# A change to a kernel

A Trainium2 kernel in raw Bass. Each change is traced through the code before it is run; then its result is given, and at the end why.

## The inputs

From the reference program:

~~~python
D_MODEL = 1024
BATCH = 1
SEQ = 256
DEPTH = 2
N_MIXERS = 2
N_A_LAYERS = (DEPTH + 1) // 2
N_B_LAYERS = DEPTH // 2
EPS = 1e-6
D_FF = ((8 * D_MODEL // 3 + 127) // 128) * 128
A_DK = 128
A_DV = 128
A_HEADS = D_MODEL // A_DK
A_CONV = 4
A_CHUNK = 64
B_HD = 64
B_HEADS = D_MODEL // B_HD
B_KV_HEADS = 4
B_WINDOW = 128
B_BLOCK = 128
DEPTH_2 = 1
HEAD_DIM = 64
ATTN_Q_HEADS = D_MODEL // (2 * HEAD_DIM)
ATTN_KV_HEADS = ATTN_Q_HEADS // 4
ATTN_GROUP = ATTN_Q_HEADS // ATTN_KV_HEADS
ATTN_WIDTH = ATTN_Q_HEADS * HEAD_DIM
KV_WIDTH = ATTN_KV_HEADS * HEAD_DIM
WINDOW = 128
BLOCK = 128
ROPE_THETA = 500000.0
ROT_DIM = HEAD_DIM // 4
RWKV_HEADS = D_MODEL // (2 * HEAD_DIM)
RWKV_WIDTH = RWKV_HEADS * HEAD_DIM
DECAY_RANK = 64
ICLR_RANK = 64
GATE_RANK = 128
N_BRANCH = 2
D_FF_2 = 4 * D_MODEL
PLE_DIM = 256
NORM_EPS = 1e-6
GN_EPS = 64e-5
O_Q = 0
O_K = O_Q + ATTN_WIDTH
O_V = O_K + KV_WIDTH
O_RWKV = O_V + KV_WIDTH
O_GATE = O_RWKV + RWKV_COLS
_drawn_inputs = setup_inputs
def setup_inputs(seed=0):
    out = dict(first_inputs(seed))
    for name, value in second_inputs(seed + 1).items():
        if name != "x":
            out[name + "_2"] = value
    return out
def setup_inputs(seed=0):
    import zlib
    import numpy as np
    out = dict(_drawn_inputs(seed))
    spreads = {}
    factors = {'ffn1_norm': 3.741,
     'ffn2_norm': 4.946,
     'a_out_norm': 4.998,
     'b_sinks': 8.577,
     'q_norm_2': 8.0,
     'k_norm_2': 8.0,
     'sink_2': 8.0,
     'w2_2': 4.435,
     'k_k_2': 4.038,
     'k_a_2': 3.266,
     'lnx_w_2': 3.857,
     'lnx_b_2': 8.0,
     'norm_ple_2': 26.328,
     'b_b_in': 6.519,
     'b_b_out': 6.877}
    for name, (base, spread) in spreads.items():
        noise = np.random.default_rng([zlib.crc32(name.encode()), seed]).standard_normal(out[name].shape)
        drawn = base * np.exp(spread * noise) if base else spread * noise
        out[name] = __import__('jax').numpy.asarray(drawn.astype(out[name].dtype))
    for name, factor in factors.items():
        out[name] = (out[name] * factor).astype(out[name].dtype)
    return out
~~~

## The kernel

This version passes the check below. Parts that the changes do not touch are left out, as marked.

~~~python
import numpy as np
import concourse.bass as bass
from concourse import mybir
F32 = mybir.dt.float32
F32R = mybir.dt.float32r
U32 = mybir.dt.uint32
ALU = mybir.AluOpType
ACT = mybir.ActivationFunctionType
AX = mybir.AxisListType
P = 128
T = 256
NB = T // P
D = 1024
KD = D // P
# ... lines 15 to 21 left out
LN_EXP = "natural_log_exp_and_others"
# ... lines 23 to 28 left out
CONST_PARTS = [
# ... lines 30 to 33 left out
def _places(parts):
    where, cols = {}, 0
# ... lines 36 to 39 left out
CONST_AT, CONST_COLS = _places(CONST_PARTS)
MASK_AT, MASK_COLS = _places(MASK_PARTS)
def constants():
# ... lines 43 to 59 left out
        for half in (0, 8):
# ... lines 61 to 63 left out
    up, upi, lo, loi = p < f, p <= f, p > f, p >= f
# ... lines 65 to 83 left out
ROWS_A = {}
ROWS_B = {}
def _rows():
    at = 0
# ... lines 88 to 90 left out
        ROWS_A[name] = (at, n)
        at += n
    n_a = at
    at = 0
    for name, n in (("a_w_conv", 96), ("w0_2", 8), ("a0_2", 8), ("r_k_2", 8), ("a_out_norm", 1),
                    ("q_norm_2", 1), ("k_norm_2", 1), ("k_k_2", 4)):
        ROWS_B[name] = (at, n)
        at += n
    return n_a, at
N_ROWS_A, N_ROWS_B = _rows()
JOBS = [("gu0", "narrow", 11), ("down0", "wide", 11), ("a_in", "narrow", 8), ("a_out", "wide", 4),
# ... lines 102 to 112 left out
IN_DMAS = 34
class Map:
    def __init__(self, nc, at, end):
        self.nc, self.at, self.end = nc, at, end
    def take(self, name, shape, dt=F32):
        n = 1
        for x in shape[1:]:
            n *= x
        n *= 1 if dt == mybir.dt.uint8 else 4
        t = self.nc.alloc_sbuf_tensor_at(name, list(shape), dt, offset=self.at)
        self.at += -(-n // 32) * 32
        assert self.at <= self.end, (name, self.at, self.end)
        return t
# ... lines 126 to 132 left out
def repeat(eng, n, body, chain=None, links=0):
# ... lines 134 to 143 left out
    if chain:
        assert chain.n - start == links, (chain.n - start, links)
# ... lines 146 to 149 left out
def build(nc, A, out, stop=None):
# ... lines 151 to 155 left out
    xT = fixed.take("xT", [P, KD, T])
    cst = fixed.take("cst", [P, CONST_COLS])
    msk = fixed.take("msk", [P, MASK_COLS], mybir.dt.uint8)
    cols = fixed.take("cols", [P, 2 * P])
    bcast = fixed.take("bcast", [P, 40])
    p_hi = fixed.take("p_hi", [P, 2, T], F32R)
    p_lo = fixed.take("p_lo", [P, 2, T], F32R)
    ba_raw = fixed.take("ba_raw", [P, KD, 16])
    small = fixed.take("small", [P, 64])
    scratch_at = fixed.at
    sq = fixed.take("sq", [P, KD, T])
    rstd = fixed.take("rstd", [P, T])
    full3 = fixed.take("full3", [P, 3, 2, T])
    h_at = fixed.at
    h_hi = fixed.take("h_hi", [P, KD, T], F32R)
    h_lo = fixed.take("h_lo", [P, KD, T], F32R)
    arena = fixed.at
    end = 229344
    m = Map(nc, arena, end)
    g_hi = m.take("g_hi", [P, NF, T], F32R)
    g_lo = m.take("g_lo", [P, NF, T], F32R)
# ... lines 177 to 186 stand in the diff
        a, b = CONST_AT[name]
        return cst[:, a:b]
    def mask8(name):
        a, b = MASK_AT[name]
        return msk[:, a:b]
    def column(name, i=0):
        if name in ROWS_A:
            return cols[:, ROWS_A[name][0] + i:ROWS_A[name][0] + i + 1]
        return cols[:, P + ROWS_B[name][0] + i:P + ROWS_B[name][0] + i + 1]
    ident = constant("ident")
    ones = constant("ones")
    ones_head = constant("ones_head")
    eps_col = cst[:, CONST_AT["tiny"][0]:CONST_AT["tiny"][0] + 1]
    one_col = cst[:, CONST_AT["tiny"][0] + 3:CONST_AT["tiny"][0] + 4]
    D_ps = nc.alloc_psum_tensor("dense_ps", [P, 4, 512], F32)
    M_ps = nc.alloc_psum_tensor("mixer_ps", [P, 4, 512], F32)
# ... lines 203 to 207 left out
    def alone(eng):
        eng.nop().then_inc(sem("passed"), 1)
# ... lines 210 to 214 left out
    dense_drained = sem("dense_drained")
# ... lines 216 to 221 left out
    h_ready = sem("h_ready")
    h_rounded, cols_ready = sem("h_rounded"), sem("cols_ready")
    act_ready = sem("act_ready")
    g_ready = sem("g_ready")
    x_loaded, const_loaded, in_loaded = sem("x_loaded"), sem("const_loaded"), sem("in_loaded")
# ... lines 227 to 245 left out
    pieces_of = {n: 2 * c if k == "narrow" else c for n, k, c in JOBS}
# ... lines 247 to 253 left out
    BEFORE = {"mixer_a": "down0", "ffn1": "a_out", "ffn2": "down1", "mixer_b": "down2", "ffn3": "b_out",
# ... lines 255 to 263 left out
    x_ready = sem("x_ready")
# ... lines 265 to 271 left out
    def wait_half(eng, job, e):
        if e == 0:
            eng.wait_ge(half_filled, wide_jobs.index(job) + 1)
        else:
            eng.wait_ge(piece_used, PIECE_OF[job] + pieces_of[job])
# ... lines 277 to 292 left out
    m.at = per_group
    o_hi = m.take("o_hi", [P, 8, T], F32R)
    o_lo = m.take("o_lo", [P, 8, T], F32R)
    m.at = per_group
# ... lines 297 to 307 left out
    at = m.at
    inv = m.take("inv_a", [P, 8, P])
    m.at = at
    g_upto = m.take("g_upto", [P, 8, P])
    at = m.at
    inv_t = m.take("inv_t_a", [P, 8, P])
    m.at = at
    v_now = m.take("v_now", [P, HG, T])
    at = m.at
    ly = m.take("ly_a", [P, 8, P])
    m.at = at
    dec_strict = m.take("dec_strict", [P, 8, P])
    m.at = at
    rest = m.take("rest_a", [P, HG, P])
    m.at = at + 8 * P * 4
# ... lines 323 to 358 left out
    def inverse_pe(pe, nt_of, x, xt, y, ready, batch, last, beside=lambda lv: None):
        low, up = slice(64, P), slice(0, 64)
# ... lines 361 to 394 left out
    def inverse_act(act, y, batch, beside=lambda lv: None):
        beside(0)
        for lv in range(1, LEVELS):
            for half in range(2):
                act.wait_ge(y_mm, 14 * batch + 2 * lv + half + 1)
                act.activation(y[:, 4 * half:4 * half + 4, :], banks(half, 1), ACT.Copy).then_inc(y_kept, 1)
            beside(lv)
    def inverse_dve(dve, nt_of, x, xt, batch, last, beside=lambda lv: None):
# ... lines 403 to 429 left out
    def mixer_a_pe(pe, run_narrow, wide):
# ... lines 431 to 444 left out
        pe.wait_ge(dense_drained, 2 + FILL_OF["a_in"] + COUNT_OF["a_in"])
# ... lines 446 to 508 left out
    def mixer_a_act(act, link, narrow, splits):
# ... lines 510 to 534 left out
        act.activation(ba_fm[:, :], M_ps[0:16, 0, 0:T], ACT.Copy).then_inc(ba_kept, 1)
# ... lines 536 to 546 left out
        def group(g):
# ... lines 548 to 551 left out
            act.activation(v_now[:, :, :], qkv[:, bass.ds(4 * g + 16, 4), :], ACT.Copy).then_inc(a_vnow, 1)
# ... lines 553 to 557 left out
            act.activation(k_tok[:, :, :], banks(0, 2), ACT.Copy).then_inc(a_ktok, 1)
# ... lines 559 to 563 left out
            act.activation(state[:, :, :], banks(1, 1), ACT.Copy).then_inc(a_state, 1)
# ... lines 565 to 574 left out
    def mixer_a_pool(pool):
        def group(g):
# ... lines 577 to 579 left out
            pool.tensor_copy(inv_t[:, :, :], over_mid(ident, 8)).then_inc(a_init, 1)
# ... lines 581 to 589 left out
    def mixer_a_dve(dve, link, narrow, splits, split_act):
# ... lines 591 to 593 left out
        split_act(ba_raw[:, :, :], ba_hi[:, :, 0:16], ba_lo[:, :, 0:16]).then_inc(ba_ready, 1)
        def conv(c, q):
# ... lines 596 to 604 left out
            last.then_inc(dense_drained, 1)
            dve.wait_ge(dense_drained, 2 + f0 + c + 1)
            dve.nop().then_inc(a_conv, 1)
        narrow("a_in", conv, 2, 0, 6)
        def z(c, q):
            dve.wait_ge(a_z, c + 1)
            zc = z_gate[:, 4 * c:4 * c + 4, :]
            dve.tensor_scalar(zc, zc, column("a_out_norm"), None, ALU.mult).then_inc(dense_drained, 1)
# ... lines 613 to 629 left out
        dve.nop().then_inc(a_gate[5], 1)
        dve.nop().then_inc(a_free, 1)
# ... lines 632 to 681 left out
        for half in range(2):
            k4 = slice(4 * half, 4 * half + 4)
            split_act(qkv[:, 16 + 4 * half:20 + 4 * half, :], o_hi[:, k4, :], o_lo[:, k4, :]).then_inc(a_osplit, 2)
# ... lines 685 to 746 left out
    def att_act(act, groups, small_, buf, base):
# ... lines 748 to 756 left out
        for n, g in enumerate(groups):
# ... lines 758 to 761 left out
            act.activation(buf["p_t"][:, n % 2, :, keep, :],
                           D_ps[:, 0:2, :].rearrange("p b (t k q) -> p (b t) k q", t=2, k=NB)[:, :, keep, :],
                           ACT.Copy).then_inc(att_ptkept, 1)
    def att_dve(dve, link, groups, small_, buf, sink, o_hi_, o_lo_, split_act, base):
# ... lines 766 to 774 left out
        def kept(n):
# ... lines 776 to 779 left out
            split_act(o_, o_hi_[:, k2, t_], o_lo_[:, k2, t_]).then_inc(att_out, 1)
# ... lines 781 to 825 left out
    def mixer_b_dve(dve, link, narrow, splits, split_act, before_norm, by_rms):
        f0 = FILL_OF["b_in"]
        def body(c, q):
            ps = D_ps[:, 2 * ((f0 + q) % 2):2 * ((f0 + q) % 2) + 2, :].rearrange("p a (k t) -> p (a k) t", t=T)
            dve.tensor_tensor(qkv_b[:, 4 * c:4 * c + 4, :], ps, by_rms(4), ALU.mult).then_inc(dense_drained, 1)
            dve.wait_ge(dense_drained, 2 + f0 + c + 1)
# ... lines 832 to 842 left out
        for e in range(2):
# ... lines 844 to 848 left out
            last.then_inc(dense_drained, 1)
# ... lines 850 to 859 left out
    at = m.at
# ... lines 861 to 863 left out
    m.at = at
    buf_c = att_buffers(m, "c")
    m.at = at2
    small_r = m.take("small_r", [P, 64])
    at = m.at
# ... lines 869 to 878 left out
    m.at = at
# ... lines 880 to 948 left out
    def load_lora(act):
        act.wait_ge(x_ready, 2)
        act.dma_start(lora[0:64, :, :], A["w2_2"][0].rearrange("d r c -> r d c")).then_inc(lora_loaded, 16)
        act.dma_start(lora[64:128, :, :], A["a2_2"][0].rearrange("d r c -> r d c")).then_inc(lora_loaded, 16)
        act.dma_start(g2w[:, :], A["g2_2"][0]).then_inc(lora_loaded, 16)
    def hybrid_pe(pe, run_narrow, wide):
        run_narrow("in2")
        pe.wait_ge(dense_drained, 2 + FILL_OF["in2"] + COUNT_OF["in2"])
# ... lines 957 to 1139 left out
    def hybrid_pool(pool):
        pool.wait_ge(x_ready, 2)
# ... lines 1142 to 1144 left out
        pool.wait_ge(dense_drained, 2 + FILL_OF["in2"] + 5)
# ... lines 1146 to 1151 left out
        pool.tensor_copy(xt_raw[:, :, :], over_mid(ident, 8)).then_inc(r_init, 1)
        pool.wait_ge(r_free, 1)
        pool.tensor_copy(x_r[:, :, :], over_mid(ident, 8))
        pool.tensor_copy(xt_r[:, :, :], over_mid(ident, 8)).then_inc(r_init, 1)
    def hybrid_act(act, link, narrow, splits):
# ... lines 1157 to 1161 left out
        def gates_(c, q):
            act.wait_ge(dense_drained, 2 + f0 + 5 + c + 1)
# ... lines 1164 to 1191 left out
        act.activation(gg[:, :, :], M_ps[:, 0:2, :].rearrange("p b (k t) -> p (b k) t", t=T), ACT.Copy).then_inc(c_g, 1)
# ... lines 1193 to 1203 left out
        def key_root(i):
            act.wait_ge(r_ssm, i + 1)
            link(act.activation(kk_rs[:, :], kk_rs[:, :], ACT.Ln, scale=2.0 ** 24))
            act.activation(kk_rs[:, :], kk_rs[:, :], ACT.Exp, scale=-0.5,
                           bias=cst[:, CONST_AT["tiny"][0] + 2:CONST_AT["tiny"][0] + 3]).then_inc(r_rk, 1)
# ... lines 1209 to 1215 left out
        def turned(i):
            act.wait_ge(r_vturn, i + 1)
            act.activation(v_tok_r[:, :, :], D_ps[:, 2, 0:T].rearrange("p (b i) -> p b i", i=P),
                           ACT.Copy).then_inc(r_vtok, 1)
            act.wait_ge(r_bkt, i + 1)
            act.activation(bk_tok[:, :, :, :], D_ps[:, 3, :].rearrange("p (d x i) -> p d x i", d=2, x=2),
                           ACT.Copy).then_inc(r_bktok, 1)
# ... lines 1223 to 1251 left out
        def apply(i):
            for phase in range(2):
                act.wait_ge(r_w, 2 * i + phase + 1)
                act.activation(w_sys[:, :, :], banks(0, 1), ACT.Copy).then_inc(r_wk, 1)
            if i and i + 1 < RT:
                act.activation(XT_R[(i + 1) % 2][:, :, :], over_mid(ident, 8), ACT.Copy).then_inc(r_init, 1)
            act.wait_ge(r_y, i + 1)
            act.activation(y_n(i), D_ps[:, 1, 0:T], ACT.Copy).then_inc(r_yk, 1)
# ... lines 1260 to 1269 left out
    def hybrid_dve(dve, link, narrow, splits, split_act, by_rms):
        f0 = FILL_OF["in2"]
        def keep(c, q):
            ps = D_ps[:, 2 * ((f0 + q) % 2):2 * ((f0 + q) % 2) + 2, :].rearrange("p a (k t) -> p (a k) t", t=T)
            if c == 0:
                dve.tensor_tensor(qk[:, 0:4, :], ps, by_rms(4), ALU.mult).then_inc(dense_drained, 1)
            elif c == 1:
                dve.tensor_tensor(qk[:, 4, :], ps[:, 0, :], rstd[:, :], ALU.mult)
                dve.tensor_tensor(v_c[:, 0, :], ps[:, 1, :], rstd[:, :], ALU.mult)
                dve.tensor_tensor(zp[:, 0:2, 1:T + 1], ps[:, 2:4, :], by_rms(2), ALU.mult).then_inc(dense_drained, 1)
            else:
                dve.tensor_tensor(zp[:, 4 * c - 6:4 * c - 2, 1:T + 1], ps, by_rms(4),
                                  ALU.mult).then_inc(dense_drained, 1)
# ... lines 1283 to 1285 left out
        def gates_(c):
            ps = D_ps[:, 2 * ((f0 + 5 + c) % 2):2 * ((f0 + 5 + c) % 2) + 2, :].rearrange("p a (k t) -> p (a k) t", t=T)
            dve.tensor_tensor(gts[:, 4 * c:4 * c + 4, :], ps, by_rms(4), ALU.mult).then_inc(dense_drained, 1)
# ... lines 1289 to 1326 left out
        dve.tensor_scalar(small_r[:, 40:44], cols[:, k_a:k_a + 4], -1.0, 1.0, ALU.mult, ALU.add).then_inc(r_free, 1)
# ... lines 1328 to 1480 left out
        for k in range(2):
            k2 = slice(2 * k, 2 * k + 2)
            split_act(zs[:, k2, :], rw_hi[:, k2, :], rw_lo[:, k2, :]).then_inc(r_split, 1)
        dve.wait_ge(r_split, 2)
        splits(2)
        for job, which in (("up_attn", 0), ("up_rwkv", 1)):
            f0 = FILL_OF[job]
            dst = merged if which == 0 else branch
            for e in range(2):
                wait_half(dve, job, e)
                ps = D_ps[:, 2 * ((f0 + e) % 2):2 * ((f0 + e) % 2) + 2, :].rearrange("p a (k t) -> p (a k) t", t=T)
                k4 = slice(4 * e, 4 * e + 4)
                dve.tensor_tensor(dst[:, k4, :], ps, gts[:, 8 * which + 4 * e:8 * which + 4 * e + 4, :],
                                  ALU.mult).then_inc(dense_drained, 1)
            splits(2 if which == 0 else 0)
        dve.wait_ge(dense_drained, 2 + FILL_OF["up_rwkv"] + 2)
        for k in range(4):
            k2 = slice(2 * k, 2 * k + 2)
            link(dve.tensor_tensor(merged[:, k2, :], merged[:, k2, :], branch[:, k2, :], ALU.add))
            split_act(merged[:, k2, :], mg_hi[:, k2, :], mg_lo[:, k2, :]).then_inc(m_ready, 1)
# ... lines 1501 to 1508 left out
    def ple_dve(dve, link, splits, norm):
        f0 = FILL_OF["ple"]
        for e in range(2):
            wait_half(dve, "ple", e)
            ps = D_ps[:, 2 * ((f0 + e) % 2):2 * ((f0 + e) % 2) + 2, :].rearrange("p a (k t) -> p (a k) t", t=T)
            dve.tensor_copy(ple_out[:, 4 * e:4 * e + 4, :], ps).then_inc(dense_drained, 1)
        norm("ple")
        splits(4)
        for e in range(2):
# ... lines 1518 to 1520 left out
            dve.tensor_tensor(xT[:, k4, :], xT[:, k4, :], ple_gate[:, k4, :], ALU.add).then_inc(x_final, 1)
    with nc.Block() as block:
        @block.sync
        def _(sp):
            def load_piece(p, src0, src1, turn=0):
                slot = p % RAW_SLOTS
                if p >= RAW_SLOTS:
                    sp.wait_ge(lo_ready, p - RAW_SLOTS + 1 + RAW_SLOTS * turn)
# ... lines 1529 to 1538 left out
                sp.dma_start(d0, src0).then_inc(raw_loaded[slot], 16)
                sp.dma_start(d1, src1).then_inc(raw_loaded[slot], 16)
            def load_gated(job):
                name, layer = gated[job]
                w = A[name][layer].rearrange("(k p) (s n) -> p k s n", p=P, s=2)
                p0 = PIECE_OF[job]
                def chunk(c, j, turn):
                    for r in range(2):
                        cols_ = w[:, 4 * r:4 * r + 4, :, bass.ds(c * 2 * P, 2 * P)]
                        load_piece(p0 + 2 * j + r, cols_[:, :, 0, :], cols_[:, :, 1, :], turn)
# ... lines 1549 to 1555 stand in the diff
                def turn(t):
                    chunk(2 * t + 2 * first, 2 * first, t)
                    chunk(2 * t + 2 * first + 1, 2 * first + 1, t)
                repeat(sp, whole, turn)
                for c in range(2 * (whole + first), n):
                    chunk(c, c, 0)
            def load_narrow(job):
                w = A[others[job]][0].rearrange("(k p) n -> p k n", p=P)
                p0, n = PIECE_OF[job], COUNT_OF[job]
# ... lines 1565 to 1571 left out
                repeat(sp, n // 2, turn)
                for c in range(n // 2 * 2, n):
                    chunk(c, c, 0)
            def load_wide(job):
                name, layer = downs.get(job) or (others[job], 0)
                w = A[name][layer].rearrange("(k p) n -> k p n", p=P)
                p0, n = PIECE_OF[job], COUNT_OF[job]
                def turn(t):
                    for r in range(4):
                        k = 2 * r + 8 * t
                        load_piece(p0 + r, w[bass.ds(k, 1)].rearrange("a p n -> (a p) n"),
                                   w[bass.ds(k + 1, 1)].rearrange("a p n -> (a p) n"), t)
# ... lines 1584 to 1596 stand in the diff
                        for c in range(2):
                            for s in range(2):
                                sp.dma_start(rows[at + 4 * c:at + 4 * c + 4, which, 64 * s:64 * s + 64],
                                             v[c, s]).then_inc(in_loaded, 16)
                                count += 1
                        sp.dma_start(rows[at + 8:at + 12, which, :],
                                     A[name][0, 1024:1536].rearrange("(r e) -> r e", e=P)).then_inc(in_loaded, 16)
                        count += 1
                        continue
                    if name in ("q_norm_2", "k_norm_2"):
                        for s in range(2):
                            sp.dma_start(rows[at:at + 1, which, 64 * s:64 * s + 64], A[name]).then_inc(in_loaded, 16)
                            count += 1
                        continue
                    ap = A[name]
                    names = "abcd"[:len(ap.shape)]
                    flat = ap if len(ap.shape) == 1 else ap.rearrange(
                        " ".join(names) + " -> (" + " ".join(names) + ")")
# ... lines 1615 to 1634 stand in the diff
                        sp.wait_ge(r_y, RT - 1)
                    {"gu": load_gated}.get(j[:2], load_wide if kind_of[j] == "wide" else load_narrow)(j)
            sp.wait_ge(out_kept, NB)
            for b in range(NB):
                sp.dma_start(out[0, b * P:(b + 1) * P, :], y_tok[:, b, :]).then_inc(out_stored, 16)
            sp.wait_ge(out_stored, 16 * NB)
        @block.tensor
        def _(pe):
# ... lines 1643 to 1646 left out
            def narrow(job):
                p0, f0 = PIECE_OF[job], FILL_OF[job]
                h0 = h_before(stage_of[job])
                def chunk(j, turn, first=False):
                    pair = (f0 + j) % 2
                    pe.wait_ge(dense_drained, f0 + j + 1 + 2 * turn)
                    for r in range(2):
                        p = p0 + 2 * j + r
                        pe.wait_ge(lo_ready, p + 1 + 4 * turn)
                        for k in range(4):
                            kt = 4 * r + k
                            if first and kt == KD - 1 and stage_of[job] in LATE_SCALE:
                                norm(stage_of[job])
                            if first and kt % 2 == 0:
                                pe.wait_ge(h_ready, h0 + kt // 2 + 1)
                            for nt in range(4):
                                def part(w):
                                    return w[:, p % 2, 512 * k + P * nt:512 * k + P * nt + P]
                                o = D_ps[:, 2 * pair + nt // 2, T * (nt % 2):T * (nt % 2) + T]
                                last = three(o, part(w_hi), part(w_lo), h_hi[:, kt, :], h_lo[:, kt, :],
                                             start=kt == 0 and nt % 2 == 0, stop=kt == KD - 1 and nt % 2 == 1)
                        if r == 0:
# ... lines 1669 to 1679 stand in the diff
                    chunk(done + 1, t)
                repeat(pe, (n - done) // 2, turn)
                for c in range(done + (n - done) // 2 * 2, n):
                    chunk(c, 0)
            def wide(job, mh, ml, ready=None, beside=lambda r: None):
                p0, f0, n = PIECE_OF[job], FILL_OF[job], COUNT_OF[job]
                pe.wait_ge(dense_drained, f0 + 2)
                for r in range(n):
# ... lines 1688 to 1701 left out
                                     mh[:, kt, :], ml[:, kt, :],
                                     start=kt == 0 and nt % 2 == 0, stop=kt == 2 * n - 1 and nt % 2 == 1)
                        if final and k == 1 and nt == 3:
                            last.then_inc(half_filled, 1)
# ... lines 1706 to 1734 stand in the diff
                elif s == "mixer_b":
                    mixer_b_pe(pe, run_narrow, wide)
                elif s == "hybrid":
                    hybrid_pe(pe, run_narrow, wide)
                elif s == "ple":
                    wide("ple", p_hi, p_lo)
                    norm(s)
                    wide("ple_gate", h_hi, h_lo, (h_ready, h_before("ple")))
            pe.wait_ge(x_final, 2)
            for b in range(NB):
                for k in range(KD):
                    last = pe.transpose(M_ps[:, (k // 4) + 2 * b, P * (k % 4):P * (k % 4) + P],
                                        xT[:, k, P * b:P * b + P], ident)
# ... lines 1748 to 1754 stand in the diff
                    pool.wait_ge(sq_ready, 2 * n + half + 1)
                    k = 4 * half
                    pool.tensor_tensor(sq[:, k:k + 2, :], sq[:, k:k + 2, :], sq[:, k + 2:k + 4, :],
                                       ALU.add).then_inc(sq_folded, 1)
# ... lines 1759 to 1763 left out
                pool.nop().then_inc(sq_folded, 1)
                if s == "ffn0":
                    pool.wait_ge(mask_loaded, 16)
                    pool.tensor_copy(msk[:, :], mask_f32[:, :]).then_inc(mask_kept, 1)
                elif s == "mixer_a":
# ... lines 1769 to 1772 left out
        def _(act):
            link = Chain(act, sem("act_chain"))
            ahead = [0]
            def split_hi(turn=0, q=0):
# ... lines 1777 to 1782 left out
                if p in HEAD_PIECES:
                    assert isinstance(turn, int)
                    for k in range(4):
                        last = act.activation(as_heads(w_hi, p % 2, k), by_heads(raw, p % RAW_SLOTS, k), ACT.Copy)
                    last.then_inc(hi_ready, 1)
                    return
                act.activation(w_hi[:, p % 2, :], raw[:, p % RAW_SLOTS, :], ACT.Copy).then_inc(hi_ready, 1)
            def splits(n):
                n = min(n, n_pieces - ahead[0])
                def turn(t):
                    for q in range(4):
                        split_hi(t, q)
                repeat(act, n // 4, turn)
                ahead[0] += n // 4 * 4
                for _ in range(n % 4):
                    split_hi()
                    ahead[0] += 1
            def narrow(job, body, links=0, first=0, n=None, close=True):
                n, p0 = n or COUNT_OF[job], PIECE_OF[job] + 2 * first
                if stage_of[job] in LATE_SCALE:
# ... lines 1803 to 1832 left out
                    body(n - 1, (n - 1) % 2)
                    split_hi(0, 1)
                    ahead[0] += 2
            def norm(stage):
# ... lines 1837 to 1844 stand in the diff
                for half in range(2):
                    if fill is None:
                        act.wait_ge(x_ready, x_ready_at(stage))
                    else:
# ... lines 1849 to 1872 stand in the diff
                    up, down = jobs_of[s]
                    f0 = FILL_OF[up]
                    def body(c, q):
                        act.wait_ge(gate_scaled, chunk_of[up] + c + 1)
                        act.activation(act2[:, q, :, :], act2[:, q, :, :], ACT.Silu).then_inc(act_ready, 1)
                    def body_relu(c, q):
                        act.wait_ge(dense_drained, 2 + f0 + c)
# ... lines 1880 to 1884 left out
                    if up == "ff1":
                        narrow(up, body_relu, 0, 0, 6, False)
                        for c in (6, 7):
                            narrow(up, lambda _c, _q: body_relu(c, c % 2), 0, c, 1, c == 7)
                    else:
                        narrow(up, body)
                    splits(pieces_of[down] - 1)
                elif s == "mixer_a":
                    mixer_a_act(act, link, narrow, splits)
                elif s == "mixer_b":
                    mixer_b_act(act, link, narrow, splits)
                elif s == "hybrid":
                    hybrid_act(act, link, narrow, splits)
                elif s == "ple":
                    ple_act(act, link, splits)
            for b in range(NB):
                act.wait_ge(out_turned, b + 1)
                act.activation(y_tok[:, b, :], M_ps[:, 2 * b:2 * b + 2, :].rearrange("p a n -> p (a n)"),
                               ACT.Copy).then_inc(out_kept, 1)
        @block.vector
        def _(dve):
# ... lines 1906 to 1920 left out
            def splits(n):
                n = min(n, n_pieces - ahead[0])
                def turn(t):
                    for q in range(4):
                        split_lo(t, q)
                repeat(dve, n // 4, turn)
                ahead[0] += n // 4 * 4
                for _ in range(n % 4):
                    split_lo()
                    ahead[0] += 1
# ... lines 1931 to 1966 left out
            def split_act(full, hi, lo):
                link(dve.tensor_copy(hi, full))
                return dve.tensor_tensor(lo, full, hi.bitcast(F32), ALU.subtract)
            def times_w(stage, halves=(0, 1)):
                name, c0 = NORM_COL[stage]
                turn_ = [st for st in STAGES if st in LATE_SCALE].index(stage)
                for j in [2 * e + i for e in halves for i in range(2)]:
# ... lines 1974 to 1977 left out
                    last.then_inc(h_ready, 1)
            def norm(stage, to_h=True):
# ... lines 1980 to 1986 left out
                if not to_h:
                    for k in range(KD):
                        last = dve.scalar_tensor_tensor(out=xT[:, k, :], in0=xT[:, k, :], scalar=column(name, c0 + k),
                                                        in1=rstd[:, :], op0=ALU.mult, op1=ALU.mult)
                    last.then_inc(x_ready, 1)
                    dve.wait_ge(x_ready, x_ready_at("hybrid"))
                    return
                for j in range(6):
                    last = None
                    if j >= 2:
                        i = j - 2
                        dve.tensor_tensor(h_lo[:, 2 * i:2 * i + 2, :], full3[:, i % 3, :, :],
                                          h_hi[:, 2 * i:2 * i + 2, :].bitcast(F32),
                                          ALU.subtract).then_inc(h_ready, 1)
                    if j < 4:
                        for k in (2 * j, 2 * j + 1):
                            last = dve.scalar_tensor_tensor(out=full3[:, j % 3, k % 2, :], in0=xT[:, k, :],
                                                            scalar=column(name, c0 + k), in1=rstd[:, :],
                                                            op0=ALU.mult, op1=ALU.mult)
                    if 1 <= j < 5:
                        i = j - 1
                        last = dve.tensor_copy(h_hi[:, 2 * i:2 * i + 2, :], full3[:, i % 3, :, :])
                    if last is not None:
                        link(last)
            def before_norm(stage, e):
                dve.wait_ge(dense_drained, 2 + fill_before(stage) + e + 1)
                times_w(stage, (e,))
            def next_stage(s):
                return STAGES[STAGES.index(s) + 1]
            def residual(job, scale):
                f0 = FILL_OF[job]
                for e in range(2):
                    pair = 2 * ((f0 + e) % 2)
                    wait_half(dve, job, e)
                    x2 = xT[:, 4 * e:4 * e + 4, :].rearrange("p k t -> p (k t)")
                    dve.scalar_tensor_tensor(out=x2, in0=D_ps[:, pair:pair + 2, :].rearrange("p a n -> p (a n)"),
                                             scalar=scale, in1=x2, op0=ALU.mult, op1=ALU.add).then_inc(dense_drained, 1)
                    if e:
                        splits(1)
                    if next_stage(stage_of[job]) in LATE_SCALE:
                        before_norm(next_stage(stage_of[job]), e)
# ... lines 2028 to 2048 stand in the diff
                if s != "ple":
                    norm(s, s != "final_norm")
                if s == "mixer_a":
                    dve.wait_ge(mask_kept, 1)
                if s in ("ffn0", "ffn1", "ffn2", "ffn3", "ffn4"):
                    up, down = jobs_of[s]
                    f0, c0 = FILL_OF[up], chunk_of[up]
                    def body(c, q):
# ... lines 2057 to 2059 left out
                        dve.tensor_tensor(full2[:, q, :, :], upper, by_rms(2), ALU.mult).then_inc(dense_drained, 1)
                        dve.wait_ge(dense_drained, 2 + f0 + c + 1)
                        dve.wait_ge(act_ready, chunk_of[up] + c + 1)
                        link(dve.tensor_tensor(full2[:, q, :, :], act2[:, q, :, :], full2[:, q, :, :], ALU.mult))
                        k = bass.ds(2 * c, 2)
                        split_act(full2[:, q, :, :], g_hi[:, k, :], g_lo[:, k, :]).then_inc(g_ready, 1)
                    def body_square(c, q):
                        for b in range(2):
                            dve.wait_ge(act_ready, chunk_of[up] + 2 * c + b + 1)
                            link(dve.tensor_tensor(full2[:, b, :, :], act2[:, b, :, :], by_rms(2), ALU.mult))
                            ins = dve.tensor_tensor(full2[:, b, :, :], full2[:, b, :, :], full2[:, b, :, :], ALU.mult)
                            if b:
                                ins.then_inc(dense_drained, 1)
                                dve.wait_ge(dense_drained, 2 + f0 + c + 1)
                            else:
                                link(ins)
                            k = bass.ds(4 * c + 2 * b, 2)
                            split_act(full2[:, b, :, :], g_hi[:, k, :], g_lo[:, k, :]).then_inc(g_ready, 1)
                    if up == "ff1":
                        narrow(up, body_square, 5, 0, 6, False)
                        for c in (6, 7):
# ... lines 2081 to 2087 stand in the diff
                    residual("a_out", 1.0)
                elif s == "mixer_b":
                    mixer_b_dve(dve, link, narrow, splits, split_act, before_norm, by_rms)
                elif s == "hybrid":
                    hybrid_dve(dve, link, narrow, splits, split_act, by_rms)
                    residual("out2", 1.0)
                elif s == "ple":
                    ple_dve(dve, link, splits, norm)
            if STAGES[-2] != "ple":
                dve.wait_ge(dense_drained, 2 + FILL_OF[jobs[-1]] + 2)
                dve.nop().then_inc(x_final, 2)
_INS = ["x", "ffn1_norm", "ffn1_w_gu", "ffn1_w_down", "mix_norm", "ffn2_norm", "ffn2_w_gu", "ffn2_w_down",
        "a_w_in", "a_w_conv", "a_A_log", "a_dt_bias", "a_out_norm", "a_w_out", "b_w_in", "b_b_in", "b_sinks",
        "b_w_out", "b_b_out", "final_norm", "p_2", "norm_mix_2", "w_in_2", "shift_mu_2", "q_norm_2", "k_norm_2",
        "sink_2", "w0_2", "w2_2", "a0_2", "a2_2", "g2_2", "k_k_2", "k_a_2", "r_k_2", "lnx_w_2", "lnx_b_2",
        "w_up_attn_2", "w_up_rwkv_2", "w_out_2", "norm_ffn_2", "w_ff1_2", "w_ff2_2", "norm_ple_2",
        "w_ple_gate_2", "w_ple_2"]
def kernel(**inputs):
# ... lines 2106 to 2110 left out
    A = {k[3:]: nc.dram_tensor(k, a.shape, mybir.dt.from_np(a.dtype), kind="ExternalInput").ap()
         for k, a in arrays.items()}
    out = nc.dram_tensor("out_0", (1, T, D), F32, kind="ExternalOutput").ap()
    build(nc, A, out)
    r = run_bass_kernel_spmd(nc, [arrays], core_ids=[0])
    return r.results[0]["out_0"]
~~~

## The check

Each version is built for the chip and then run in the instruction-level simulator with its race detector on. The run must end, and the outputs must be finite and agree with the reference within bounds. A version can fail by a data race, a semaphore race, a deadlock, NaN or inf, wrong values, a read of memory that it has not written, or a refusal by the build. The simulator fills memory that was never written with NaN and refuses most reads of bytes that still belong to an earlier tile.

## Change 1, to the kernel above

~~~diff
--- before.py
+++ after.py
@@ -177,10 +177,10 @@
     act2 = m.take("act2", [P, 2, 2, T])
     full2 = m.take("full2", [P, 2, 2, T])
     mask_f32 = m.take("mask_f32", [P, MASK_COLS])
+    rows = m.take("rows", [P, 2, P])
+    p_tok = m.take("p_tok", [P, NB, 2 * P])
     m = Map(nc, arena, end)
-    rows = m.take("rows", [P, 2, P])
     x_tok = m.take("x_tok", [P, NB, D])
-    p_tok = m.take("p_tok", [P, NB, 2 * P])
     m = Map(nc, arena, end)
     y_tok = m.take("y_tok", [P, NB, D])
     def constant(name):
@@ -1549,7 +1549,9 @@
                 first = 1 if p0 == 0 else 0
                 if first:
                     chunk(0, 0, 0)
+                    sp.dma_start(cst[:, P:CONST_COLS], A["consts"][:, P:CONST_COLS]).then_inc(const_loaded, 16)
                     chunk(1, 1, 0)
+                    load_rest()
                     sp.dma_start(mask_f32[:, :], A["masks"]).then_inc(mask_loaded, 16)
                 n = COUNT_OF[job]
                 whole = n // 2 - first
@@ -1584,13 +1586,13 @@
                 repeat(sp, n // 4, turn)
                 for r in range(n // 4 * 4, n):
                     load_piece(p0 + r, w[2 * r], w[2 * r + 1])
-            def load_rows():
+            def load_rows(names_):
                 def rows_of(name):
                     if name in ROWS_A:
                         return 0, *ROWS_A[name]
                     return 1, *ROWS_B[name]
                 count = 0
-                for name in list(ROWS_A) + list(ROWS_B):
+                for name in names_:
                     which, at, n = rows_of(name)
                     if name == "b_b_in":
                         v = A[name][0, 0:1024].rearrange("(c s t d) -> c s t d", c=2, s=2, t=4)
@@ -1615,20 +1617,22 @@
                     sp.dma_start(rows[at:at + n, which, :], flat.rearrange("(r e) -> r e", e=P)).then_inc(in_loaded, 16)
                     count += 1
                 return count
+            def load_rest():
+                for b in range(NB):
+                    sp.dma_start(p_tok[:, b, :], A["p_2"][0, 0, b * P:(b + 1) * P, :]).then_inc(in_loaded, 16)
+                n_rows = load_rows((list(ROWS_A) + list(ROWS_B))[1:])
+                assert n_rows == IN_DMAS - 8, n_rows
+                at = 0
+                for name, n in (("a_A_log", 8), ("a_dt_bias", 8), ("b_sinks", 16), ("sink_2", 8)):
+                    sp.dma_start(bcast[:, at:at + n], A[name].to_broadcast((P, n))).then_inc(in_loaded, 16)
+                    at += n
+                with nc.allow_non_contiguous_dma(reason="the last 16 columns of w_in"):
+                    sp.dma_start(ba_raw[:, :, :],
+                                 A["a_w_in"][0, :, 4096:4112].rearrange("(k p) n -> p k n", p=P)).then_inc(in_loaded, 16)
+            sp.dma_start(cst[:, 0:P], A["consts"][:, 0:P]).then_inc(const_loaded, 16)
+            load_rows(list(ROWS_A)[:1])
             for b in range(NB):
                 sp.dma_start(x_tok[:, b, :], A["x"][0, b * P:(b + 1) * P, :]).then_inc(x_loaded, 16)
-            sp.dma_start(cst[:, :], A["consts"]).then_inc(const_loaded, 16)
-            for b in range(NB):
-                sp.dma_start(p_tok[:, b, :], A["p_2"][0, 0, b * P:(b + 1) * P, :]).then_inc(in_loaded, 16)
-            n_rows = load_rows()
-            assert n_rows == IN_DMAS - 7, n_rows
-            at = 0
-            for name, n in (("a_A_log", 8), ("a_dt_bias", 8), ("b_sinks", 16), ("sink_2", 8)):
-                sp.dma_start(bcast[:, at:at + n], A[name].to_broadcast((P, n))).then_inc(in_loaded, 16)
-                at += n
-            with nc.allow_non_contiguous_dma(reason="the last 16 columns of w_in"):
-                sp.dma_start(ba_raw[:, :, :],
-                             A["a_w_in"][0, :, 4096:4112].rearrange("(k p) n -> p k n", p=P)).then_inc(in_loaded, 16)
             for s in STAGES:
                 for j in jobs_of.get(s, []):
                     if j == "up_rwkv":
@@ -1669,11 +1673,12 @@
                             last.then_inc(piece_used, 1)
                     last.then_inc(piece_used, 1)
                 return chunk
-            def run_narrow(job):
+            def run_narrow(job, after_two=lambda: None):
                 n = COUNT_OF[job]
                 chunk = narrow(job)
                 for c in range(2):
                     chunk(c, 0, first=c == 0)
+                after_two()
                 done = 2
                 def turn(t):
                     chunk(done, t)
@@ -1706,29 +1711,36 @@
                     last.then_inc(piece_used, 1)
                     beside(r)
             def norm(stage):
+                if stage == "ffn0":
+                    pe.wait_ge(const_loaded, 32)
                 pe.wait_ge(sq_summed, NORM[stage] + 1)
                 pe.matmul(M_ps[:, 0, 0:T], ones, sq[:, 0, :], start=True, stop=True).then_inc(ss_ready, 1)
             pe.wait_ge(const_loaded, 16)
+            pe.wait_ge(in_loaded, 16)
+            n0 = ROWS_A["ffn1_norm"][1]
+            pe.transpose(M_ps[:, 2, T:T + n0], rows[0:n0, 0, :], ident[0:n0, 0:n0])
             pe.wait_ge(x_loaded, 16 * NB)
-            for b in range(NB):
-                for k in range(KD):
-                    bank = M_ps if k < 4 else D_ps
-                    last = pe.transpose(bank[:, k % 4, P * b:P * b + P], x_tok[:, b, P * k:P * k + P], ident)
-            last.then_inc(start_turned, 1)
-            pe.wait_ge(in_loaded, 16 * IN_DMAS)
-            pe.wait_ge(x_ready, 1)
-            for b in range(NB):
-                for k in range(2):
-                    pe.transpose(M_ps[:, 1, T * k + P * b:T * k + P * b + P], p_tok[:, b, P * k:P * k + P], ident)
-            for i, n in enumerate((N_ROWS_A, N_ROWS_B)):
-                last = pe.transpose(M_ps[:, 2 + i, T:T + n], rows[0:n, i, :], ident[0:n, 0:n])
-            last.then_inc(start_turned, 1)
+            for k in (0, 4):
+                for b in range(NB):
+                    for i in range(4):
+                        last = pe.transpose((M_ps if k == 0 else D_ps)[:, i, P * b:P * b + P],
+                                            x_tok[:, b, P * (k + i):P * (k + i) + P], ident)
+                last.then_inc(start_turned, 1)
+            def rest_turned():
+                pe.wait_ge(in_loaded, 16 * IN_DMAS)
+                pe.wait_ge(x_ready, 1)
+                for b in range(NB):
+                    for k in range(2):
+                        pe.transpose(M_ps[:, 1, T * k + P * b:T * k + P * b + P], p_tok[:, b, P * k:P * k + P], ident)
+                for i, n in enumerate((N_ROWS_A, N_ROWS_B)):
+                    last = pe.transpose(M_ps[:, 2 + i, T:T + n], rows[0:n, i, :], ident[0:n, 0:n])
+                last.then_inc(start_turned, 1)
             for s in STAGES[1:-1]:
                 if s not in LATE_SCALE and s != "ple":
                     norm(s)
                 if s in ("ffn0", "ffn1", "ffn2", "ffn3", "ffn4"):
                     up, down = jobs_of[s]
-                    run_narrow(up)
+                    run_narrow(up, after_two=rest_turned if s == "ffn0" else lambda: None)
                     wide(down, g_hi, g_lo, (g_ready, chunk_of[up]))
                 elif s == "mixer_a":
                     mixer_a_pe(pe, run_narrow, wide)
@@ -1748,7 +1760,7 @@
                 last.then_inc(out_turned, 1)
         @block.gpsimd
         def _(pool):
-            pool.wait_ge(const_loaded, 16)
+            pool.wait_ge(const_loaded, 32)
             for s in STAGES[1:-1]:
                 n = NORM[s]
                 for half in range(2):
@@ -1837,8 +1849,8 @@
                 n = NORM[stage]
                 fill = fill_before(stage)
                 late = stage in LATE_SCALE
-                if stage == "ffn0":
-                    act.wait_ge(cols_ready, 1)
+                if stage in ("ffn0", "mixer_a"):
+                    act.wait_ge(cols_ready, 1 + (stage == "mixer_a"))
                 def square(half):
                     act.activation(sq[:, 4 * half:4 * half + 4, :], xT[:, 4 * half:4 * half + 4, :],
                                    ACT.Square).then_inc(sq_ready, 1)
@@ -1849,24 +1861,30 @@
                         act.wait_ge(dense_drained, 2 + fill + half + 1)
                     if late:
                         name, c0 = NORM_COL[stage]
+                        if stage == "ffn0" and half:
+                            act.wait_ge(dense_drained, 2)
                         for k in range(4 * half, 4 * half + 4):
                             ins = act.activation(h_hi[:, k, :], xT[:, k, :], ACT.Copy, scale=column(name, c0 + k))
                             if k % 2:
                                 ins.then_inc(h_rounded, 1)
                     else:
                         square(half)
-                    if half == 0 and stage in BEFORE:
+                    if half == 0 and stage in BEFORE or stage == "ffn0" and half == 0:
                         splits(1)
                 if late:
                     square(0)
                     square(1)
                     splits(1)
                 act.preload_act_table_set(LN_EXP)
+                if stage == "ffn0":
+                    act.wait_ge(const_loaded, 32)
                 act.wait_ge(ss_ready, n + 1)
                 link(act.activation(rstd[:, :], M_ps[:, 0, 0:T], ACT.Ln, bias=eps_col, scale=1.0 / D))
                 act.activation(rstd[:, :], rstd[:, :], ACT.Exp, scale=-0.5).then_inc(rstd_ready, 1)
-            act.wait_ge(const_loaded, 16)
-            splits(2)
+            act.preload_act_table_set(LN_EXP)
+            splits(1)
+            act.wait_ge(start_turned, 2)
+            act.activation(xT[:, 4:8, :], D_ps[:, :, 0:T], ACT.Copy).then_inc(dense_drained, 2)
             for s in STAGES[1:-1]:
                 norm(s)
                 if s in ("ffn0", "ffn1", "ffn2", "ffn3", "ffn4"):
@@ -2028,21 +2046,22 @@
             def by_rms(n):
                 return over_mid(rstd[:, :], n)
             dve.wait_ge(start_turned, 1)
-            dve.tensor_copy(xT[:, 0:4, :], M_ps[:, :, 0:T])
-            dve.tensor_copy(xT[:, 4:8, :], D_ps[:, :, 0:T]).then_inc(x_ready, 1)
+            n0 = ROWS_A["ffn1_norm"][1]
+            dve.tensor_copy(cols[:, 0:n0], M_ps[:, 2, T:T + n0]).then_inc(cols_ready, 1)
+            dve.tensor_copy(xT[:, 0:4, :], M_ps[:, :, 0:T]).then_inc(x_ready, 1)
             dve.wait_ge(x_ready, 1)
-            dve.nop().then_inc(dense_drained, 2)
-            dve.wait_ge(start_turned, 2)
-            dve.tensor_copy(cols[:, 0:N_ROWS_A], M_ps[:, 2, T:T + N_ROWS_A])
-            dve.tensor_copy(cols[:, P:P + N_ROWS_B], M_ps[:, 3, T:T + N_ROWS_B]).then_inc(cols_ready, 1)
             dve.wait_ge(cols_ready, 1)
+            splits(1)
             times_w("ffn0", (0,))
             splits(1)
             times_w("ffn0", (1,))
-            splits(1)
-            dve.wait_ge(h_ready, 4)
-            link(dve.tensor_copy(full3[:, 0, :, :], M_ps[:, 1, :].rearrange("p (k t) -> p k t", t=T)))
-            link(split_act(full3[:, 0, :, :], p_hi[:, :, :], p_lo[:, :, :]))
+            def rest_kept():
+                dve.wait_ge(start_turned, 3)
+                dve.tensor_copy(cols[:, n0:N_ROWS_A], M_ps[:, 2, T + n0:T + N_ROWS_A])
+                dve.tensor_copy(cols[:, P:P + N_ROWS_B], M_ps[:, 3, T:T + N_ROWS_B]).then_inc(cols_ready, 1)
+                link(dve.tensor_copy(full3[:, 0, :, :], M_ps[:, 1, :].rearrange("p (k t) -> p k t", t=T)))
+                link(split_act(full3[:, 0, :, :], p_hi[:, :, :], p_lo[:, :, :]))
+                dve.wait_ge(cols_ready, 2)
             for s in STAGES[1:-1]:
                 if s == "hybrid":
                     times_w(s)
@@ -2081,7 +2100,12 @@
                             narrow(up, lambda _c, _q: body_square(c, c % 2), 0, c, 1, c == 7)
                     else:
                         narrow(up, body, 2)
-                    splits(pieces_of[down] - 1)
+                    if s == "ffn0":
+                        splits(4)
+                        rest_kept()
+                        splits(pieces_of[down] - 5)
+                    else:
+                        splits(pieces_of[down] - 1)
                     residual(down, 1.0 if up == "ff1" else 0.5)
                 elif s == "mixer_a":
                     mixer_a_dve(dve, link, narrow, splits, split_act)
~~~

### Trace

1. The hunks, in order.
   - (a) `rows` (1024 B per partition) and `p_tok` (2048 B) move behind `mask_f32`; `x_tok` moves to the arena start.
   - (b) `load_gated`, first job: `cst[:, P:CONST_COLS]` is loaded after chunk 0, and `load_rest()` is called after chunk 1.
   - (c) `load_rows` takes a name list. `load_rest` carries the late loads on `in_loaded`. At the start come `cst[:, 0:P]`, one row group, then x.
   - (d) `run_narrow` gains `after_two`.
   - (e) PE: waits on `const_loaded` 16 and 32 and `in_loaded` 16. An early transpose goes to `M_ps` bank 2, the x transposes are split in halves, and `rest_turned` is new.
   - (f) Pool waits for `const_loaded` 32.
   - (g) ACT: `cols_ready` 1 then 2, `const_loaded` 32, its own copy of xT 4:8, and `dense_drained` +2.
   - (h) DVE: early `cols`, xT 0:4, `rest_kept`, and the order of splits.

2. Hunk (a), lifetimes. Could g writes reach `rows` before the late transpose reads it? `g_hi` and `g_lo` start at the arena; `rows` and `p_tok` now stand behind them, `act2`, `full2` and `mask_f32`, so `g_hi.take` does not cover them. `x_tok` still overlays g, but `split_act(..., g_hi...)` follows chunk 0 of PE, behind the x transposes in PE order. Mixer tensors come in later stages, after `rest_kept` has waited `start_turned` 3. Space grows by about 3 KiB there; the total cannot be formed because the fixed tensors are partly left out.

3. DMA counts. `IN_DMAS = 34`. Before: 2 for `p_tok`, 27 for rows, 4 for `bcast`, 1 for `ba_raw`: 34. Now one row group goes early and the assertion asks `IN_DMAS - 8` = 26, so 1 + 2 + 26 + 4 + 1 = 34. `wait_ge(in_loaded, 16 * IN_DMAS)` = 544 is reachable. `list(ROWS_A)[:1]` must be `ffn1_norm` at row 0; the lines naming it are left out.

4. The early constants. SP issues `cst[:, 0:P]` with `const_loaded` +16, the row group with `in_loaded` +16, then two x DMAs. `load_gated` then runs `chunk(0, 0, 0)`, which is pieces 0 and 1, and `cst[:, P:CONST_COLS]` with another `const_loaded` +16. PE does `pe.wait_ge(const_loaded, 16)` and then uses `ident`. Can the second DMA supply part of those 16? Only a wait on SP between the two would prevent it.
   `load_piece` waits only `if p >= RAW_SLOTS`. The value of `RAW_SLOTS` is left out, but the wait form `p - RAW_SLOTS + 1 + RAW_SLOTS * turn` and four pieces per turn fit only 4. Pieces 0 to 3 then issue with no wait. Neither DMA waits for anything PE does.

5. The same for `in_loaded`. `pe.wait_ge(in_loaded, 16)` stands for "the `ffn1_norm` rows have landed". `chunk(1, 1, 0)` issues pieces 2 and 3, again without a wait, and `load_rest()` then issues 33 further DMAs on `in_loaded`, starting with `p_tok`. No line of SP waits for PE's read of the first value. So 16 can be composed of increments from several DMAs.
   The Trainium skill's page on DMA states that a DMA's 16 increments come from engines that finish independently, that an HWDGE copy on k engines gets 16 − k immediately from the sequencer, and that two DMAs in flight on one semaphore let a wait pass before the first has landed; completion is not FIFO per issuing engine.
   A `p_tok` load of 128 partitions sprays over 16. The threshold 16 is therefore not tied to the first DMA. If it passes early, `pe.transpose(M_ps[:, 2, T:T + n0], rows[0:n0, 0, :], ...)` reads rows still in flight.

6. Does a neighbouring wait close this? The next PE wait, `x_loaded, 16 * NB`, comes after the transpose. For constants, `const_loaded` 32 is waited in `norm`, after `ident` has been used. These totals close the late reads of `ones` and `eps_col` but not the two first waits. The earlier version put one DMA on `const_loaded` and waited for the full `16 * IN_DMAS`, so neither partial threshold existed there.

7. PSUM at the start. PE puts the norm columns in `M_ps` bank 2 at T..T+n0, then x tiles 0:4 in columns 0:T of banks 0..3, and `start_turned` 1 follows. DVE waits 1 before reading `M_ps`, while PE turns tiles 4:8 into `D_ps`: other banks. ACT waits `start_turned` 2 before reading `D_ps`. `rest_turned` writes banks 1, 2 and 3 after `x_ready` 1, which the DVE xT copy raises after the `cols` copy in its in-order queue. The norm matmul uses bank 0 and needs `sq_summed`, which depends on xT. No conflict shows.

8. `dense_drained`. ACT raises it by 2 after its `D_ps` copy; PE chunk 0 waits 1 and chunk 1 waits 2. DVE increments come only after PE has filled a chunk. `h_hi` of half 1 waits `dense_drained` 2 on ACT itself, and that copy was earlier in ACT order.

9. Splits and deadlock. ACT splits one piece before norm, one at half 0, one after the squares: 3, as 2 + 1 before. DVE splits one before `times_w("ffn0", (0,))` and one between: 2, as before. PE reaches `rest_turned` after chunk 1; `rest_kept` follows DVE's whole gated loop and 4 splits. ACT's `mixer_a` wait for `cols_ready` 2 is met by the `rest_kept` copy. No cycle shows. The removed `h_ready` 4 wait stood before the `full3` write.

10. Weighing. Buffers, banks, counts and progress hold on the printed lines. What stands are two partial waits, `const_loaded` 16 and `in_loaded` 16, on semaphores that later unordered DMAs also raise. The first is met at PE's first instruction. The shared increments exist on every schedule, while stale data arises only on some, so the forecast is a semaphore race. What remains doubtful is whether the detector takes one queue's completions as ordered.

Verdict before the run: it fails with a semaphore race (chance of passing: 27 in 100).

### Result

The version failed with a semaphore race.

~~~text
SemaphoreRace: SP (I-171) increments semaphore 121:const_loaded from 16 to 32 and is not ordered after PE (I-1263)'s wait for it >= 16, which can be met by SP (I-163) (incremented it to 16) and also by this update: on hardware the wait may pass after either.
~~~

## Trying a fix

Steps 4 and 5 found it: SP I-171, the `cst[:, P:CONST_COLS]` load, raises `const_loaded` 16 to 32 unordered after PE I-1263's wait or SP I-163's increment. `load_rest()` repeats the slip on `in_loaded`. SP must await each first 16 before adding more.

~~~diff
--- before.py
+++ after.py
@@ -1550,6 +1550,8 @@
                 if first:
                     chunk(0, 0, 0)
+                    sp.wait_ge(const_loaded, 16)
                     sp.dma_start(cst[:, P:CONST_COLS], A["consts"][:, P:CONST_COLS]).then_inc(const_loaded, 16)
                     chunk(1, 1, 0)
+                    sp.wait_ge(in_loaded, 16)
                     load_rest()
                     sp.dma_start(mask_f32[:, :], A["masks"]).then_inc(mask_loaded, 16)
~~~

Each later increment now follows the increments that PE's first wait counted, so neither 16 can be composed from two loads. Totals stay 32 and 544. Both SP waits are met by DMAs already issued without waiting for another engine, so no deadlock cycle is added. The remaining risk is a second fault hidden behind this one, such as the dropped `h_ready` wait or the left-out lines of `times_w`; it weighs less than the evidence for the repair. Chance of passing: 77 in 100.

The patched version passed the check.

The run confirms that the patched version passes; it was not run on a chip. The patch cures the fault by ordering the issue, but the two waits went in together, so the one on `in_loaded` is not proven alone. "SP must await each first 16" is too strong: semaphores of their own for the early loads would also do. Given up is SP issuing the second `cst` load and `chunk(1, 1, 0)` before the early constants land, and `load_rest()` before both early loads land.

## Why change 1 failed

A wait for at least a count proves the first load only if later increments that it does not count come after that wait or after the increments it counted. The Trainium skill's page on DMA gives the ground: a copy's engines finish independently, so two copies in flight on one semaphore can fill each other's count. It reports stale reads from this on trn2, so on a chip `ident` could be incomplete at the first transpose. Before the change, one DMA loaded all of `cst`, and 16 was its full count.

The trace in hindsight. Steps 4 and 5 decided it. Step 4's "Only a wait on SP between the two would prevent it" is too narrow: a semaphore for the early part alone would prevent it as well.

Step 4 inferred 4 for the left-out constant `RAW_SLOTS` from the form of the wait, and steps 3 and 5 rested on the left-out contents of the first row group. The result settles step 10's doubt for these two loads: the detector does not take their increments of `const_loaded` on one queue as ordered.

The wait for `in_loaded` 16 in step 5 is of the same kind. The message of the failing run does not report it, and the patched version orders it too.

To carry over. When a wait counts fewer DMAs than raise its semaphore, check that every increment it does not count is ordered after that wait or after the increments that it counted. Where neither holds, order the later DMA, raise the count to cover it, or give the early load a semaphore of its own.
